# A change to a kernel

A Trainium2 kernel in raw Bass. Each change is traced through the code before it is run; then its result is given, and at the end why.

## The inputs

From the reference program:

~~~python
D_MODEL = 1024
BATCH = 1
SEQ = 256
DEPTH = 2
CHUNK = 64
EPS = 1e-6
ROPE_BASE = 10000.0
RET_HEADS = 4
RET_DIM = 128
RET_VDIM = 128
ATT_HEADS = 8
ATT_DIM = 64
ATT_LEFT_CHUNKS = 8
REL_CLIP = 128
REL_SIZE = CHUNK - 1 + REL_CLIP + 1
SB_HEADS = 16
SB_DIM = 64
SB_BLOCK = 128
N_EXPERTS = 16
N_GROUPS = 4
TOP_K = 2
D_EXPERT = 512
N_EVEN = (DEPTH + 1) // 2
N_ODD = DEPTH // 2
RET_W = RET_HEADS * RET_DIM
RET_VW = RET_HEADS * RET_VDIM
ATT_W = ATT_HEADS * ATT_DIM
EVEN_IN = 2 * RET_W + 2 * RET_VW + 3 * ATT_W
EVEN_MIX = RET_VW + ATT_W
EVEN_SPLITS = (RET_W, 2 * RET_W, 2 * RET_W + RET_VW, 2 * RET_W + 2 * RET_VW,
               2 * RET_W + 2 * RET_VW + ATT_W, 2 * RET_W + 2 * RET_VW + 2 * ATT_W)
SB_W = SB_HEADS * SB_DIM
ODD_IN = 3 * SB_W
HEAD_DIM = 64
N_A_LAYERS = DEPTH // 2
N_B_LAYERS = DEPTH - N_A_LAYERS
MEM_LEN = 256
MEM_HEADS = 4
MEM_W = MEM_HEADS * HEAD_DIM
RWKV_HEADS = (D_MODEL - MEM_W) // HEAD_DIM
RWKV_W = RWKV_HEADS * HEAD_DIM
BLOCK = 128
def setup_inputs(seed=0):
    out = dict(first_inputs(seed))
    for name, value in second_inputs(seed + 1).items():
        if name != "x":
            out[name + "_2"] = value
    return out
def setup_inputs(seed=0):
    import zlib
    import numpy as np
    out = dict(_drawn_inputs(seed))
    spreads = {}
    factors = {'att_q_norm_g': 8.0,
     'att_k_norm_g': 3.64,
     'ffn_pre_norm_2': 4.765,
     'mix_norm_2': 3.517,
     'ffn_post_norm_2': 5.769,
     'mem_norm_2': 8.0,
     'mem_q_norm_2': 8.0,
     'mem_k_norm_2': 8.0,
     'a_w_up_2': 5.368,
     'a_a0_2': 3.176,
     'a_kk_scale_2': 64.0,
     'a_k_a_2': 6.016,
     'a_lnx_g_2': 52.633,
     'a_lnx_b_2': 64.0,
     'b_q_norm_2': 8.0,
     'kv_norm_2': 22.355,
     'kv_k_norm_2': 21.697,
     'rel_bias_2': 17.36}
    for name, (base, spread) in spreads.items():
        noise = np.random.default_rng([zlib.crc32(name.encode()), seed]).standard_normal(out[name].shape)
        drawn = base * np.exp(spread * noise) if base else spread * noise
        out[name] = __import__('jax').numpy.asarray(drawn.astype(out[name].dtype))
    for name, factor in factors.items():
        out[name] = (out[name] * factor).astype(out[name].dtype)
    return out
~~~

## The kernel

This version passes the check below. Parts that the changes do not touch are left out, as marked.

~~~python
from contextlib import ExitStack
import math
import numpy as np
import concourse.bass as bass
from concourse import mybir
F32 = mybir.dt.float32
F32R = mybir.dt.float32r
BF16 = mybir.dt.bfloat16
U32 = mybir.dt.uint32
I32 = mybir.dt.int32
ALU = mybir.AluOpType
ACT = mybir.ActivationFunctionType
AX = mybir.AxisListType
P = 128
T = 256
NT = T // P
D = 1024
KD = D // P
# ... lines 19 to 40 left out
ADA_W = 6 * D
# ... lines 42 to 175 left out
def plan():
# ... lines 177 to 180 left out
    p.gemm("even_out", D)
    p.moe("moe0", ("egate", MOD_AT + 6, 0), ("mod_rows", 5))
    p.gemm("odd_in", ODD_W, feat=range(4))
    p.gemm("odd_out", D)
# ... lines 185 to 189 left out
    p.gemm("a_out", D)
# ... lines 191 to 194 left out
    p.gemm("b_q", D)
    p.gemm("b_out", D, deep=4)
# ... lines 197 to 209 left out
HT, XN, PROJ, ROWS, WORK = 0, 2048, 4096, 11264, 15360
# ... lines 211 to 219 left out
def squares(nm):
    if nm == "n_pre1":
        return []
    if nm not in STREAMED:
        return [(t, 0, D, 0, None) for t in range(NT)]
    src = NORM_OF[nm]
    kind, at, new = X_STEPS[src], X_BASE[src], ("x_new", X_NEW[src])
    if kind == "tokens":
        return [(0, 0, D, 0, ("x_piece", at + 2)), (1, 0, 512, 0, ("x_piece", at + 3)), (1, 512, D, 1, new)]
    if kind == "halves":
        return [(0, 0, 512, 0, ("x_piece", at + 1)), (1, 0, 512, 0, ("x_piece", at + 2)),
                (0, 512, D, 1, ("x_piece", at + 3)), (1, 512, D, 1, new)]
    return [(0, 0, 512, 0, ("x_piece", at + 1)), (1, 0, 512, 0, ("x_piece", at + 1)),
            (0, 512, D, 1, ("x_piece", at + 2)), (1, 512, D, 1, new)]
# ... lines 234 to 241 left out
def build(nc, a, out):
    ctx = ExitStack()
    with ctx:
# ... lines 245 to 247 left out
        def sem(name):
            if name not in sems:
                sems[name] = ctx.enter_context(nc.semaphore(name))
            return sems[name]
# ... lines 252 to 260 left out
        x = sb("x", [P, NT, D])
# ... lines 262 to 276 left out
        def view(off, *dims):
            n = int(np.prod(dims))
            v = pool[:, off:off + n]
            if len(dims) == 2:
                return v.rearrange("p (a b) -> p a b", a=dims[0])
            if len(dims) == 3:
                return v.rearrange("p (a b c) -> p a b c", a=dims[0], b=dims[1])
            return v
        off = 0
        K = {}
        for nm, w in (("ident", 128), ("ones", 128), ("neg_from", 128), ("neg_ones", 128), ("chunk_incl", 128),
                      ("head_ones", 128), ("head_cols", 2), ("lower", 16), ("head_slide", 22)):
# ... lines 289 to 291 left out
        hT = view(HT, KD, T)
        xn = view(XN, NT, D)
        acc = view(PROJ, ADA_W)
        acc_0 = [view(PROJ, PIECE), view(ROWS, PIECE), view(ROWS + PIECE, PIECE)]
        grow = [[view(ROWS + 2048 * l + 1024 * j, D) for j in range(2)] for l in range(2)]
# ... lines 297 to 316 left out
        memx = view(ROWS, NT, D)
# ... lines 318 to 326 left out
        for g_, nm in SPLIT_OF.items():
# ... lines 328 to 331 left out
            return bank(NORM_BANK[nm] + k % 4)[:, T * (k // 4):T * (k // 4) + T]
        proj_e = view(PROJ, NT, EVEN_W)
        decay_t = view(WORK, 4, 384)
        rope_c = view(WORK + 1536, NT, 64)
        rope_s = view(WORK + 1664, NT, 64)
        att_ban = view(WORK + 1792, 384)
        qk_t = view(WORK + 2176, 8, T)
        ret_s = view(WORK + 4224, 2, 384)
        att_p = view(WORK + 4992, 2, 768)
        att_pt = view(WORK + 6528, 768)
        anti = view(WORK + 7296, P)
        rot_a = view(WORK + 4992, 2, 512)
        rot_b = view(WORK + 6016, 2, 512)
        def bias_att(h, t):
            o = HT + 384 * h if h < 5 else ROWS + 2048 + 384 * (h - 5)
            return view(o, P) if t == 0 else view(o + P, T)
        qf = view(PROJ, KD, T)
        kf = view(PROJ + 2048, KD, T)
        v_o = view(PROJ + 4096, NT, D)
        SBW = WORK
        sb_abs = [view(SBW + 1536 * i, 384) for i in range(2)]
        sb_sp = [view(SBW + 1536 * i + 384, 384) for i in range(2)]
        sb_a = [view(SBW + 1536 * i + 768, 384) for i in range(2)]
        sb_zero = view(SBW + 3072, P)
        comb_b = view(WORK, 4, T)
        sel = view(WORK + 1024, NT, 384)
        sel_t = view(WORK + 1792, 3, T)
        small = view(WORK + 2560, 1024)
        route = view(WORK + 3584, 160)
        slot_no, rank_no, member_no = route[:, 0:P], route[:, P:P + 16], route[:, P + 16:P + 32]
        slots_a, slots_b = view(HT, KD, T), view(PROJ + ADA_W, KD, P)
        y_slots = [view(XN, D), view(XN + D, D), view(WORK, D)]
        hid = [view(WORK + 4096, 2, HC), view(WORK + 4608, 2, HC)]
        comb_t = view(WORK + 5120, T)[0:NE, :]
        ada1 = [view(WORK + 6144 + ADA_PART * i, ADA_PART) for i in range(2)]
        rt = view(WORK + 5376, 512)
        rt_sc, comb_tok = rt[:, 0:32], rt[:, 448:480]
        mem_kt = view(ROWS + 3072, 2, T)
        mem_v = view(ROWS + 3584, NT, 256)
        mem_kv = view(WORK, NT, 512)
        q_mem_a = view(PROJ + 5120, NT, 256)
        F = view(PROJ, SHIFT_TILES, T)
        sh_tmp = [view(PROJ + 5632 + 260 * i, 260) for i in range(4)]
        W = [view(WORK + 1536 * i, 6, T) for i in range(6)]
        Wf = [view(WORK + 1536 * i, 1536) for i in range(6)]
        Fr, Fk, Fv = F[:, 0:6, :], F[:, 6:12, :], F[:, 12:18, :]
        rw_reset = view(XN + D, T)
        rk_cols = view(XN + D + T, 6, 2)
        ka_rest = view(XN + D + T + 12, 6)
        q_mem_t = view(PROJ + 5632, 2, T)
        mem_p = view(PROJ + 6144, 2, T)
        mem_pt = view(PROJ + 6656, T)
        e_up, e_down = view(ROWS, 1536), view(ROWS + 1536, 6, T)
        key_norm = W[5][0:12, 0, :]
        head_spread = view(ROWS, 768)[0:12]
        v_tok, b_tok, k_tok = (view(WORK + 1536 * i, NT, 768) for i in range(3))
        TT = pool[:, ROWS:ROWS + 1536].rearrange("p (i m n) -> p i m n", i=6, m=4)
        U = view(WORK + 6144, NT, 768)
        gate = view(HT, NT, 768)
        kk_tok = xn[:, :, 0:768]
        t_lt = [[view(PROJ + 3072 + 512 * r + 256 * s_, 4, CHUNK) for s_ in range(2)] for r in range(2)]
        t_t = [view(PROJ + 4096 + 256 * s_, 4, CHUNK) for s_ in range(2)]
        t_x = [view(PROJ + 4608 + 256 * s_, 4, CHUNK) for s_ in range(2)]
        t_m = [view(PROJ + 5120 + 256 * s_, 4, CHUNK) for s_ in range(2)]
        turn = pool[:, ROWS + 1536:ROWS + 3840].rearrange("p (w c n) -> p w c n", w=2, c=3)
        neg_g = [view(PROJ + 5632 + 512 * r, NT, P) for r in range(2)]
        neg_h = [view(PROJ + 5888 + 512 * r, NT, P) for r in range(2)]
        out_m = [
            pool[:, WORK + 4608 + 512 * r:WORK + 5120 + 512 * r].rearrange("p (e w t n) -> p e w t n", e=2, w=2, t=NT)
            for r in range(2)]
        state = pool[:, WORK + 7680:WORK + 8832].rearrange("p (c i n) -> p c i n", c=3, i=6)
        y_r = xn[:, :, 0:768]
        yc = view(WORK + 4608, NT, 768)
        y_add = rwkv_par[:, 0:1536].rearrange("p (t n) -> p t n", t=NT)
        kd_t = view(PROJ, 6, T)
        v_d = view(PROJ + 1536, NT, 768)
        kd = view(WORK, NT, 768)
        q_d = view(PROJ + 3072, NT, D)
        qd_t = view(PROJ + 5120, 8, T)
        def bias_dil(g, h, t):
            o = WORK + 384 * (4 * g + h)
            return view(o, P) if t == 0 else view(o + P, T)
        def job(kind, h, t):
            half = slice(64 * (h % 2), 64 * (h % 2) + 64)
            qs = slice(P * t, P * t + P)
            if kind == "att":
                n = P * (t + 1)
                return ([dict(q=qk_t[half, h // 2, qs], k=qk_t[half, 4 + h // 2, 0:n], n=n,
                              bias=bias_att(h, t),
                              v=[proj_e[:, kt, 3072 + 64 * h:3136 + 64 * h] for kt in range(t + 1)])],
                        xn[:, t, 512 + 64 * h:576 + 64 * h])
            if kind in ("mem0", "mem1"):
                q = q_mem_t[half, h // 2, qs] if kind == "mem0" else qd_t[half, 6 + h // 2, qs]
                o = xn[:, t, 768 + 64 * h:832 + 64 * h] if kind == "mem0" else \
                    xn[:, t, 256 + 64 * h:320 + 64 * h]
                return ([dict(q=q, k=mem_kt[half, h // 2, :], n=T, bias=None,
# ... lines 428 to 600 left out
                    pl.tensor_tensor(b_, b_, att_ban[:, 0:P] if t == 0 else att_ban[:, P:384], ALU.add)\
                      .then_inc(sem("bias_banned"), 1)
            pl.wait_ge(sem("x_new"), 1)
            pl.dma_start(acc, a["c_zero"].partition_broadcast(P)).then_inc(sem("ada_b_in"), 16)
            pl.dma_start(route, a["c_route"]).then_inc(sem("route_in"), 16)
            pl.wait_ge(sem("ada_b_in"), 64)
            pl.dma_start(acc[0:1, :], a["ada_b"][1:2, :]).then_inc(sem("ada_b_in"), 16)
            ada_1 = a["ada_w"][1].rearrange("(p t) (q n) -> p t q n", t=KD, q=4)
            pl.dma_start(ada1[0], ada_1[:, 0, 0, :]).then_inc(sem("ada1_landed0"), 16)
            for n in range(1, ADA_PARTS):
                if n > 1:
                    pl.wait_ge(sem("ada1_used"), n - 1)
                pl.dma_start(ada1[n % 2], ada_1[:, n // 4, n % 4, :]).then_inc(sem(f"ada1_landed{n % 2}"), 16)
            pl.wait_ge(sem("x_new"), 3)
            pl.dma_start(route, a["c_route"]).then_inc(sem("route_in"), 16)
            pl.wait_ge(sem("x_new"), 4)
            pl.dma_start(memx, a["mem_2"].rearrange("a (t p) d -> p (a t) d", p=P)).then_inc(sem("mem_in"), 16)
            pl.wait_ge(sem("norm_T"), 8 * (NORMS.index("n_mix0") + 1))
            pl.dma_start(rw_reset, a["c_reset"]).then_inc(sem("reset_in"), 16)
            pl.wait_ge(sem("x_new"), 7)
            pl.dma_start(memx, a["mem_2"].rearrange("a (t p) d -> p (a t) d", p=P)).then_inc(sem("mem_in"), 16)
            pl.wait_ge(sem("x_new"), 8)
            pl.wait_ge(sem("heads_ok"), 5)
            pl.wait_ge(sem("w_used"), PL.done_at[PL.gemms["b_q"]["base"]])
            for g in range(3):
                for h in range(4):
                    for t in range(NT):
                        toeplitz(bias_dil(g, h, t), 8 + 4 * g + h, t).then_inc(sem("bias_in"), 16)
            pl.dma_start(anti, a["c_anti"]).then_inc(sem("bias_in"), 16)
        def flat(v):
            return v if len(v.shape) == 2 else v.rearrange("p a b -> p (a b)")
        def blocks_tok(src, tiles, dst):
            s = [src(j, t) for j in range(tiles) for t in range(NT)]
            return [(s[4 * b:4 * b + 4], dst(2 * b, min(2, tiles - 2 * b))) for b in range(-(-tiles // 2))]
        def blocks_feat(srcv, dst):
            s = [srcv[:, i, P * t:P * t + P] for t in range(NT) for i in range(6)]
            return [(s[4 * b:4 * b + 4], dst[:, 512 * b:512 * b + 512]) for b in range(3)]
        def into(v):
            return lambda j, n: flat(v[:, j:j + n, :])
        TRS = {
            "ret_qk": blocks_tok(lambda j, t: proj_e[:, t, P * j:P * j + P], 8, into(qk_t)),
            "att_qk": blocks_tok(lambda j, t: proj_e[:, t, 2048 + P * j:2048 + P * j + P], 8, into(qk_t)),
            "even_mix": blocks_tok(lambda j, t: xn[:, t, P * j:P * j + P], 8, into(hT)),
            "odd_mix": blocks_tok(lambda j, t: xn[:, t, P * j:P * j + P], 8, into(hT)),
# ... lines 645 to 654 stand in the diff
            "dil_q": blocks_tok(lambda j, t: q_d[:, t, P * j:P * j + P], 8, into(qd_t)),
            "b_mix": blocks_tok(lambda j, t: xn[:, t, P * j:P * j + P], 4, into(hT)),
        }
        TR_BASE, n = {}, 0
        for nm, bl in TRS.items():
            TR_BASE[nm] = n
            n += len(bl)
        def tr_counts(nm):
            e = TR_BASE[nm] + len(TRS[nm])
            return (e + 1) // 2, e // 2
        @block.tensor
        def _(pe):
            def transposes(nm, *ready):
                for r in ready:
                    pe.wait_ge(sem(r[0]), r[1])
                for i, (srcs, _) in enumerate(TRS[nm]):
                    B = TR_BASE[nm] + i
                    e = B - 4
                    if e >= 0:
                        pe.wait_ge(sem("tr_act" if e % 2 == 0 else "tr_dve"), e // 2 + 1)
                    for k, src in enumerate(srcs):
                        m = pe.transpose(bank(4 + B % 4)[:, P * k:P * k + P], src, ident)
                    m.then_inc(sem("tr_done"), 1)
            def transposed(nm):
                na, nd = tr_counts(nm)
                if na > 0:
                    pe.wait_ge(sem("tr_act"), na)
                if nd > 0:
                    pe.wait_ge(sem("tr_dve"), nd)
            def norm(nm):
                n = NORMS.index(nm)
                for t in range(NT):
                    pe.wait_ge(sem("norm_xn"), 2 * n + t + 1)
                    for k in range(KD):
                        if nm.startswith("n_moe") and t == NT - 1 and k >= 4:
                            pe.wait_ge(sem("norm_dve" if k % 2 else "norm_act"), 4 * SHIFTED.index(nm) + (k - 4) // 2 + 1)
                        elif nm != "n_even" and t == NT - 1 and k >= 4:
                            pe.wait_ge(sem("h_split_lo"), SPLIT_BASE[nm] + k - 3)
                        m = pe.matmul(norm_ps(nm, k)[:, P * t:P * t + P], NSRC[nm][:, t, P * k:P * k + P], norm_diag[:, t, :],
                                      start=True, stop=True)
                        if t == NT - 1:
                            m.then_inc(sem("norm_T"), 1)
                if nm == "n_even":
                    pe.wait_ge(sem("ada_used"), KD)
# ... lines 699 to 740 left out
            def swiglu(nm):
# ... lines 742 to 758 left out
                def down(c):
# ... lines 760 to 762 left out
                    wh, wl = (w[:, (U0 + n) % 3, :].rearrange("p (k n) -> p k n", n=D) for w in (w_hi, w_lo))
# ... lines 764 to 822 left out
            def modulation(columns, rows):
# ... lines 824 to 826 left out
                for j in columns:
                    for k in range(KD):
                        m = pe.matmul(bank(4)[:, KD * j + k:KD * j + k + 1], sums(D * (0, 1, 3, 4)[j] + P * k, P),
                                      K["ones"][:, 0:1], start=True, stop=True)
                m.then_inc(sem("mod_cols"), 1)
                for j in rows:
                    for h in range(2):
                        m = pe.matmul(bank(2 * j + h), K["ones"], sums(D * (2, 5)[j] + 512 * h, 512),
# ... lines 835 to 837 left out
            def modulation_1(n):
                if n == 0:
                    pe.wait_ge(sem("ada1_used"), ADA_PARTS)
                    pe.wait_ge(sem("wide_in"), 1)
                    for j in range(4):
                        for k in range(KD):
                            m = pe.matmul(bank(3)[:, KD * j + k:KD * j + k + 1],
                                          acc[:, D * (0, 1, 3, 4)[j] + P * k:D * (0, 1, 3, 4)[j] + P * k + P],
                                          K["ones"][:, 0:1], start=True, stop=True)
                    m.then_inc(sem("mod_cols"), 1)
                else:
# ... lines 849 to 853 left out
                    pe.matmul(bank(3), K["ones"], acc[:, D * (2, 5)[j] + 512 * h:D * (2, 5)[j] + 512 * h + 512],
# ... lines 855 to 875 left out
            for h in range(5):
# ... lines 877 to 883 left out
                if h >= 1:
# ... lines 885 to 889 left out
                    v = proj_e[:, :, D + P * g:D + P * g + P]
# ... lines 891 to 924 left out
            def moe(nm):
# ... lines 926 to 957 left out
                def wide_down(c):
# ... lines 959 to 961 left out
                    wh, wl = halves(n, D)
# ... lines 963 to 1031 left out
                def turn(e):
# ... lines 1033 to 1037 left out
                    for f in range(4):
                        m = pe.transpose(bank(2)[:, P * f:P * f + P], flat(hid[e % 2])[:, P * f:P * f + P], ident)
                    m.then_inc(sem("hid_turned"), 1)
                def expert_down(e):
# ... lines 1042 to 1045 left out
                    for half in range(2):
                        n = at["edown", e, half]
                        pe.wait_ge(sem("w_lo"), U0 + n + 1)
                        wh, wl = halves(n, D)
# ... lines 1050 to 1141 left out
            router(1)
            moe("moe1")
            norm("n_pre0")
            swiglu("pre0")
            norm("n_mem0")
            gemm("mem0")
            transposes("mem0_k", ("heads_ok", 2))
            norm("n_mix0")
            gemm("a_in")
            pe.wait_ge(sem("shift_mixed"), SHIFT_TILES)
            for e in moved("a_in", 5):
                pe.wait_ge(sem(e[0]), e[1])
            pe.wait_ge(sem("rwkv_in"), 96)
            par = rwkv_par
            pe.wait_ge(sem("rw_low"), 2)
            for i in range(6):
                o = slice(T * (i % 2), T * (i % 2) + T)
                m = pe.matmul(bank(i // 2)[:, o], par[0:64, P * i:P * i + P], F[0:64, 18, :], start=True, stop=True)
                m_a = pe.matmul(bank(3 + i // 2)[:, o], par[64:P, P * i:P * i + P], F[64:P, 18, :], start=True, stop=True)
            m.then_inc(sem("rw_up_ps"), 1)
            m_a.then_inc(sem("rw_up_ps"), 1)
            pe.wait_ge(sem("rw_low"), 3)
            for i in range(6):
                m = pe.matmul(bank(6)[0:12, 0:T], K["head_slide"][:, 10 - 2 * i:22 - 2 * i], W[4][:, i, :], start=i == 0,
                              stop=i == 5)
            m.then_inc(sem("rw_ss_ps"), 1)
            for n in range(6):
                t, s = n // 3, n % 3
                if n == 2:
                    pe.wait_ge(sem("rw_sig"), 1)
                m = pe.matmul(bank((7, 0, 1)[n // 2])[:, T * (n % 2):T * (n % 2) + T], F[:, 19, P * t:P * t + P],
                              par[:, 768 + T * s:768 + T * s + T], start=True, stop=True)
            m.then_inc(sem("rw_up_ps"), 1)
            def key_norms(pairs):
                for i in pairs:
                    m = pe.matmul(bank((1, 3, 5)[i // 2])[:, T * (i % 2):T * (i % 2) + T], head_spread[:, P * i:P * i + P], key_norm,
                                  start=True, stop=True)
                m.then_inc(sem("rw_ss_ps"), 1)
            pe.wait_ge(sem("rw_sig"), 2)
            pe.wait_ge(sem("rw_gate"), 1)
            pe.wait_ge(sem("rw_kkn"), 1)
            key_norms(range(4))
            transposes("mem0_q", ("heads_ok", 3))
            transposed("mem0_q")
# ... lines 1186 to 1202 stand in the diff
            def chunk_products(g, banks, left, right):
                for s in range(2):
                    for t in range(NT):
                        for q in range(2):
                            tk, o = slice(P * t + 64 * q, P * t + 64 * q + 64), P * s + 64 * t
                            for e in range(2):
                                m = pe.matmul(bank(banks[e])[halves[q], o:o + 64], left[halves[e], 2 * g + s, tk],
                                              right[halves[e], 2 * g + s, tk], start=True, stop=True)
                                m_last[e] = m
            m_last = [None, None]
            def first_level(g):
                for s in range(2):
                    pe.matmul(bank(2 + 2 * s)[:, 0:T], ident, four_eye, start=True, stop=False, skip_group_check=True)
                chunk_products(g, (0, 1), W[3], W[5])
                for m in m_last:
                    m.then_inc(sem("rw_x_ps"), 1)
            def later(g):
                chunk_products(g, (6, 7), W[5], W[3])
                for m in m_last:
                    m.then_inc(sem("rw_l_ps"), 1)
            later(0)
            first_level(0)
            for g in range(3):
                for l in range(6):
                    for s in range(2):
                        i = 2 * g + s
                        pe.wait_ge(sem("rw_x"), 12 * g + 2 * l + s + 1)
                        if l > 0:
                            pe.wait_ge(sem(f"rw_tt{s}"), 6 * g + l)
                        if l == 0:
                            pe.matmul(bank(2 + 2 * s)[:, 0:T], ident, flat(t_x[s]), start=False, stop=False,
                                      skip_group_check=True).then_inc(sem("rw_t_ps"), 1)
                        elif l < 5:
                            for m4 in range(4):
                                for hq in halves:
                                    m = pe.matmul(bank(2 + 2 * s)[hq, 64 * m4:64 * m4 + 64], TT[hq, i, m4, :],
                                                  t_x[s][hq, m4, :], start=False, stop=l == 4, skip_group_check=True)
                                    m_last[hq.start // 64] = m
                            for m in m_last:
                                m.then_inc(sem("rw_t_ps"), 1)
                        if l == 0:
                            if g > 0:
                                pe.wait_ge(sem(f"rw_tt{s}"), 6 * g)
                            pe.matmul(bank(3 + 2 * s)[:, 0:T], ident, four_eye, start=True, stop=False,
# ... lines 1247 to 1267 left out
                    if l == 0:
                        chunk_products(g, (6, 7), Fk, W[3])
# ... lines 1270 to 1296 left out
            for i in range(7):
                if i < 6:
                    if i > 0:
                        pe.wait_ge(sem("rw_bk"), i)
                    for w, left in enumerate((W[5], Fk)):
# ... lines 1302 to 1312 left out
                    for m4 in range(4):
                        t, o = m4 % 2, 128 * i + 64 * (m4 // 2)
                        for w, right in enumerate((kk_tok, U)):
# ... lines 1316 to 1321 left out
                if i >= 1:
# ... lines 1323 to 1325 left out
                    if j > 0:
                        pe.wait_ge(sem("rw_b"), j)
# ... lines 1328 to 1363 left out
            pe.wait_ge(sem("rw_b"), 6)
            pe.wait_ge(sem("rw_r"), 6)
            pe.wait_ge(sem("pe_rows"), 2)
            for c in range(1, 4):
# ... lines 1368 to 1372 left out
                if c < 3:
                    pe.matmul(bank(3 + c)[:, 0:384], ident, flat(state[:, c - 1]), start=False, stop=False,
# ... lines 1375 to 1419 left out
        def _(act):
            done = [0]
            def step(ins):
                done[0] += 1
                ins.then_inc(sem("act_step"), 1)
                act.wait_ge(sem("act_step"), done[0])
            def norm(nm):
# ... lines 1427 to 1441 left out
                for i, (t, lo, hi, half, after) in enumerate(SQ[nm]):
# ... lines 1443 to 1446 left out
                    if t not in [q[0] for q in SQ[nm][i + 1:]]:
# ... lines 1448 to 1450 left out
                        act.activation(rstd[:, t:t + 1], ss[:, 2 * t + half:2 * t + half + 1], ACT.Sqrt, scale=1.0 / D,
# ... lines 1452 to 1477 left out
            def gemm(nm, last=None):
# ... lines 1479 to 1482 left out
                for c in range(g["n"]):
# ... lines 1484 to 1495 left out
                    elif kind == "feat":
                        act.activation(flat(dst[:, 0:2, :]), ps, ACT.Copy,
# ... lines 1498 to 1512 left out
            def transposes(nm):
                for i, (srcs, dst) in enumerate(TRS[nm]):
                    B = TR_BASE[nm] + i
                    if B % 2 == 0:
                        act.wait_ge(sem("tr_done"), B + 1)
                        src = bank(4 + B % 4)[:, 0:P * len(srcs)]
                        act.activation(dst, src if len(dst.shape) == 2 else src.rearrange("p (t n) -> p t n", t=NT),
                                       ACT.Copy).then_inc(sem("tr_act"), 1)
# ... lines 1521 to 1539 left out
            def swiglu(nm, beside=None):
# ... lines 1541 to 1546 left out
                for c in range(FFN_CHUNKS):
# ... lines 1548 to 1550 left out
                    act.activation(flat(hid[c % 2]), bank(4 + 2 * (c % 2)), ACT.Silu).then_inc(sem("silu_done"), 1)
# ... lines 1552 to 1613 left out
            def router(layer):
# ... lines 1615 to 1617 left out
                act.activation(flat(comb_b[:, 0:2, :]), bank(6), ACT.Copy).then_inc(sem("comb_act"), 1)
            def moe(nm, norm_nm):
# ... lines 1620 to 1632 left out
                for c in range(WIDE):
# ... lines 1634 to 1636 left out
                    act.activation(flat(hid[c % 2]), bank(4), ACT.Silu).then_inc(sem("silu_done"), 1)
                    if c == 0:
                        split(3)
                        act.wait_ge(sem("sel_T_ps"), 2 * layer + 1)
                        act.activation(flat(sel_t[:, 0:2, :]), bank(6), ACT.Copy).then_inc(sem("side_act"), 1)
# ... lines 1642 to 1656 left out
                def turned(e):
                    act.wait_ge(sem("hid_turned"), SPARSE * layer + e + 1)
                    act.activation(flat(hid_hi[:, e % 2]), bank(2), ACT.Copy).then_inc(sem("hid_round"), 1)
                slots(0)
                slots(1)
                for e in range(SPARSE):
# ... lines 1663 to 1675 left out
                    act.activation(flat(hid[e % 2]), bank(4), ACT.Silu).then_inc(sem("silu_done"), 1)
# ... lines 1677 to 1717 left out
            heads(2)
            transposes("mem0_k")
            split_piece("a_in", 0, 0)
            split_piece("a_in", 1, 1)
            norm("n_mix0")
            def low_parts():
                act.wait_ge(sem("shift_mixed"), SHIFT_TILES)
                act.activation(F[0:64, 18, :], F[0:64, 18, :], ACT.Tanh).then_inc(sem("rw_low"), 1)
                act.activation(F[:, 19, :], F[:, 19, :], ACT.Sigmoid).then_inc(sem("rw_low"), 1)
                for i in range(6):
                    m = act.activation(W[4][:, i, :], Fk[:, i, :], ACT.Square, scale=rcols[:, 32 + i:33 + i])
                m.then_inc(sem("rw_low"), 1)
            gemm("a_in", low_parts)
            act.wait_ge(sem("rw_up_ps"), 2)
            for i in range(6):
                m = act.activation(W[0][:, i, :], bank(i // 2)[:, T * (i % 2):T * (i % 2) + T], ACT.Sigmoid,
                                   bias=rcols[:, 20 + i:21 + i])
            m.then_inc(sem("rw_sig"), 1)
            for i in range(6):
                m = act.activation(W[1][:, i, :], bank(3 + i // 2)[:, T * (i % 2):T * (i % 2) + T], ACT.Sigmoid,
                                   bias=rcols[:, 26 + i:27 + i])
            m.then_inc(sem("rw_sig"), 1)
            heads(3)
            act.wait_ge(sem("rw_ss"), 2)
            act.activation(key_norm, key_norm, ACT.Sqrt).then_inc(sem("rw_kkn"), 1)
            act.wait_ge(sem("rw_up_ps"), 3)
            for n in range(3):
                m = act.activation(flat(gate)[:, 512 * n:512 * n + 512], bank((7, 0, 1)[n]), ACT.Copy)
            m.then_inc(sem("rw_gate"), 1)
            act.wait_ge(sem("rw_sig"), 2)
            act.wait_ge(sem("rw_ss_ps"), 1)
            for i in range(6):
                m = act.activation(W[4][:, i, :], W[1][:, i, :], ACT.Identity, scale=rcols[:, 38 + i:39 + i],
                                   bias=ka_rest[:, i:i + 1])
            m.then_inc(sem("rw_sig"), 1)
            transposes("mem0_q")
            def decays(j):
                if j == 2:
                    act.wait_ge(sem("rw_prev"), 1)
                    act.activation(Wf[0], Wf[0], ACT.Exp, scale=-DECAY).then_inc(sem("rw_dec"), 1)
                elif j == 4:
                    act.wait_ge(sem("rw_ss_ps"), 3)
                    act.activation(e_up, Wf[2], ACT.Exp, scale=DECAY).then_inc(sem("rw_dec"), 1)
# ... lines 1761 to 1767 stand in the diff
                act.wait_ge(sem("rw_l_ps"), 4 * g + 2)
                for s in range(2):
                    act.activation(t_lt[g % 2][s].rearrange("p (e t) n -> p e (t n)", e=2),
                                   psum[:, 6:8, P * s:P * s + P], ACT.Copy).then_inc(sem("rw_lt"), 1)
            later(0)
            for g in range(3):
                for l in range(6):
                    for s in range(2):
                        i = 2 * g + s
                        if l < 5:
                            act.wait_ge(sem("rw_t_ps"), TPS[g, l, s])
                            act.activation(flat(t_t[s]), bank(2 + 2 * s)[:, 0:T], ACT.Copy).then_inc(sem("rw_t"), 1)
                        if s == 1:
                            act.wait_ge(sem("rw_tt_ps"), 24 * g + 4 * l + 4)
                            act.activation(flat(TT[:, i]), bank(5)[:, 0:T], ACT.Copy).then_inc(sem("rw_tt1"), 1)
                    if l == 3:
                        for s in range(2):
                            i = 2 * g + s
                            act.wait_ge(sem("rw_u_ps"), 2 * i + 2)
                            act.activation(U[:, :, P * i:P * i + P].rearrange("p t (e n) -> p t e n", e=2),
                                           bank(6 + s)[:, 0:T].rearrange("p (e t n) -> p t e n", e=2, t=NT), ACT.Copy)\
                               .then_inc(sem("rw_u"), 1)
                    if l == 5 and g < 2:
                        later(g + 1)
            for i in range(7):
                if i < 6:
                    act.wait_ge(sem("rw_gh_ps"), 2 * i + 2)
                    src = bank(3).rearrange("p (e t w n) -> p w t e n", e=2, t=NT, w=2)
                    for w, dst in enumerate((neg_g[i % 2], neg_h[i % 2])):
                        m = act.activation(dst.rearrange("p t (e n) -> p t e n", e=2), src[:, w], ACT.Copy, scale=-1.0)
                    m.then_inc(sem("rw_gh"), 1)
                if i >= 1:
                    j = i - 1
                    act.wait_ge(sem("rw_turn_ps"), 2 * j + 2)
                    act.wait_ge(sem("rw_r"), j + 1)
                    cols = slice(64 * j, 64 * j + 64)
                    act.activation(turn[:, :, 0:3:2, cols], bank(6)[:, 0:T].rearrange("p (w c n) -> p w c n", w=2, c=2),
                                   ACT.Copy)
                    act.activation(turn[:, :, 1, cols], bank(7)[:, 0:T].rearrange("p (w n) -> p w n", w=2)[:, :, 0:64],
                                   ACT.Copy).then_inc(sem("rw_b"), 1)
                if i == 4:
                    split_piece("a_out", 0, 0)
            for t in range(NT):
# ... lines 1811 to 1857 left out
        def _(dve):
            done = [0]
            def step(ins):
                done[0] += 1
                ins.then_inc(sem("dve_step"), 1)
                dve.wait_ge(sem("dve_step"), done[0])
            def norm(nm):
                n = NORMS.index(nm)
                def first_part(t):
                    mine = [i for i, q in enumerate(SQ[nm]) if q[0] == t]
                    if len(mine) == 2:
                        dve.wait_ge(sem("norm_ss"), SQ_BASE[nm] + mine[0] + 1)
                        dve.tensor_scalar(var[:, t:t + 1], ss[:, 2 * t:2 * t + 1], 1.0 / D, EPS, ALU.mult, ALU.add)\
# ... lines 1871 to 1912 left out
            def gemm(nm, then=None):
# ... lines 1914 to 1917 left out
                for c in range(g["n"]):
# ... lines 1919 to 1929 left out
                    elif kind == "feat":
                        dve.tensor_scalar(flat(dst[:, 2:4, :]), ps, 0.125 if c < 2 else 1.0, None, ALU.mult)\
# ... lines 1932 to 1965 left out
            def transposes(nm):
                for i, (srcs, dst) in enumerate(TRS[nm]):
                    B = TR_BASE[nm] + i
                    if B % 2 == 1:
                        dve.wait_ge(sem("tr_done"), B + 1)
                        src = bank(4 + B % 4)[:, 0:P * len(srcs)]
                        dve.tensor_copy(dst, src if len(dst.shape) == 2 else src.rearrange("p (t n) -> p t n", t=NT))\
                           .then_inc(sem("tr_dve"), 1)
            def heads(n, parts, width, gains, between=None):
                col = 0
                for v in parts:
                    H = v.shape[1]
                    sq = pool[:, XN:XN + H * width].rearrange("p (h d) -> p h d", h=H) if n > 1 else \
# ... lines 1979 to 2039 left out
            def swiglu(nm, then=None, beside=None):
# ... lines 2041 to 2046 left out
                def product(c):
# ... lines 2048 to 2050 left out
                    dve.tensor_tensor(flat(h), flat(h), bank(5 + 2 * (c % 2)), ALU.mult).then_inc(sem("hid_prod"), 1)
                    dve.wait_ge(sem("hid_prod"), P0 + c + 1)
                    dve.tensor_copy(flat(hid_hi[:, c % 2]), flat(h)).then_inc(sem("hid_round"), 1)
                    dve.wait_ge(sem("hid_round"), G0 + c + 1)
                    dve.tensor_tensor(flat(hid_lo[:, c % 2]), flat(h), flat(hid_hi[:, c % 2]).bitcast(F32), ALU.subtract)\
# ... lines 2056 to 2161 left out
            def router(layer):
# ... lines 2163 to 2241 left out
                dve.tensor_copy(flat(comb_b[:, 2:4, :]), bank(7)).then_inc(sem("comb_dve"), 1)
            comb_slots = small[:, 288:300]
            def moe(nm, norm_nm, then):
# ... lines 2245 to 2249 left out
                def product(c):
# ... lines 2251 to 2253 left out
                    dve.tensor_tensor(flat(h), flat(h), bank(5), ALU.mult).then_inc(sem("hid_prod"), 1)
# ... lines 2255 to 2260 left out
                    dve.tensor_copy(flat(hid_hi[:, c % 2]), flat(h)).then_inc(sem("hid_round"), 1)
                    dve.wait_ge(sem("hid_round"), G0 + c + 1)
                    dve.tensor_tensor(flat(hid_lo[:, c % 2]), flat(h), flat(hid_hi[:, c % 2]).bitcast(F32), ALU.subtract)\
# ... lines 2264 to 2306 left out
                def turned(e):
                    i = WIDE + e
                    dve.wait_ge(sem("hid_round"), G0 + i + 1)
                    dve.tensor_tensor(flat(hid_lo[:, e % 2]), bank(2), flat(hid_hi[:, e % 2]).bitcast(F32), ALU.subtract)\
# ... lines 2311 to 2322 left out
                for e in range(SPARSE):
# ... lines 2324 to 2346 left out
                    dve.scalar_tensor_tensor(out=flat(hid[e % 2]), in0=flat(hid[e % 2]), scalar=comb_slots[:, e:e + 1],
# ... lines 2348 to 2428 left out
            dve.wait_ge(sem("shift_mixed"), SHIFT_TILES)
            dve.wait_ge(sem("rwkv_in"), 96)
            par = rwkv_par
            for e in moved("a_in", 5):
                dve.wait_ge(sem(e[0]), e[1])
            mq = [q_mem_a[:, t, :].rearrange("p (h d) -> p h d", h=4) for t in range(NT)]
            dve.wait_ge(sem("norm_T"), 8 * (NORMS.index("n_mix0") + 1))
            def scans(pairs):
                for i in pairs:
                    m = dve.tensor_tensor_scan(W[2][:, i, :], rw_reset, W[0][:, i, :], 0.0, ALU.mult, ALU.add)
                step(m)
            def key_sums():
                dve.wait_ge(sem("rw_ss_ps"), 1)
                dve.tensor_scalar(key_norm, bank(6)[0:12, 0:T], 1e-24, None, ALU.max).then_inc(sem("rw_ss"), 1)
                dve.wait_ge(sem("rw_ss"), 1)
                dve.reciprocal(key_norm, key_norm).then_inc(sem("rw_ss"), 1)
                dve.wait_ge(sem("rw_sig"), 1)
                dve.wait_ge(sem("reset_in"), 16)
                scans(range(2))
            dve.tensor_scalar(ka_rest, rcols[:, 38:44], -1.0, 1.0, ALU.mult, ALU.add)
            dve.tensor_copy(head_spread.rearrange("p (h n) -> p h n", h=12), bc(ident[0:12, 0:12].unsqueeze(2), [12, 12, 64]))
            dve.tensor_tensor(rk_cols, bc(rcols[:, 44:50].unsqueeze(2), [P, 6, 2]),
                              bc(K["head_cols"].unsqueeze(1), [P, 6, 2]), ALU.mult)
            heads(3, mq, 64, [(0, 4, 2, 0.125)], key_sums)
            dve.memset(tiny[:, 160:161], 0.0).then_inc(sem("heads_ok"), 1)
            transposes("mem0_q")
            def prepare(j):
                if j < 2:
                    scans((2 * j + 2, 2 * j + 3))
                elif j == 2:
                    dve.tensor_tensor(Wf[0], Wf[2], Wf[0], ALU.subtract).then_inc(sem("rw_prev"), 1)
                elif j < 5:
                    dve.wait_ge(sem("rw_ss_ps"), j - 1)
                    for i in range(4) if j == 3 else range(4, 6):
                        m = dve.scalar_tensor_tensor(
                            out=W[3][:, i, :], in0=Fk[:, i, :], scalar=rcols[:, 32 + i:33 + i],
                            in1=bank((1, 3, 5)[i // 2])[:, T * (i % 2):T * (i % 2) + T], op0=ALU.mult, op1=ALU.mult)
                    step(m)
                elif j == 5:
                    dve.wait_ge(sem("rw_sig"), 3)
                    step(dve.tensor_tensor(flat(Fk), flat(Fk), Wf[4], ALU.mult))
                elif j == 6:
                    dve.tensor_tensor(Wf[4], flat(Fr), flat(Fk), ALU.mult).then_inc(sem("rw_rk"), 1)
                elif j == 7:
# ... lines 2473 to 2492 stand in the diff
                return v.rearrange("p (m n) -> p m n", n=CHUNK)
            def over(mask, *dims):
                for _ in dims:
                    mask = mask.unsqueeze(1)
                return bc(mask, [P, *dims, CHUNK])
            for g in range(3):
                for l in range(6):
                    for s in range(2):
                        if l == 0:
                            dve.wait_ge(sem("rw_x_ps"), 22 * g + 2)
                            src = psum[:, 0:2, P * s:P * s + P].rearrange("p e (t n) -> p e t n", t=NT)
                            dst, mask = t_x[s].rearrange("p (e t) n -> p e t n", e=2), over(levels[:, 0, :], 2, NT)
                        else:
                            dve.wait_ge(sem("rw_x_ps"), 22 * g + 4 * l + 2 * s)
                            src, dst, mask = tiles(bank(s)[:, 0:T]), t_x[s], over(levels[:, l, :], 4)
                        dve.tensor_tensor(dst, src, mask, ALU.mult).then_inc(sem("rw_x"), 1)
                    dve.wait_ge(sem("rw_tt_ps"), 24 * g + 4 * l + 2)
                    dve.tensor_copy(flat(TT[:, 2 * g]), bank(3)[:, 0:T]).then_inc(sem("rw_tt0"), 1)
                    if l == 1:
                        dve.wait_ge(sem("rw_l_ps"), 4 * g + 4)
                        for s in range(2):
                            src = psum[:, 6:8, P * s:P * s + P].rearrange("p e (t n) -> p e t n", t=NT)
                            dve.tensor_tensor(t_m[s].rearrange("p (e t) n -> p e t n", e=2), src, over(strict, 2, NT),
                                              ALU.mult).then_inc(sem("rw_m"), 1)
            dve.wait_ge(sem("rw_gate"), 1)
            for i in range(7):
                if i < 6:
                    dve.wait_ge(sem("rw_bk_ps"), 2 * i + 2)
                    dve.tensor_tensor(out_m[i % 2].rearrange("p e w t n -> p e (w t) n"),
                                      psum[:, 4:6, 0:T].rearrange("p e (m n) -> p e m n", m=4), over(inc, 2, 4), ALU.mult)\
                       .then_inc(sem("rw_bk"), 1)
                if i >= 1:
                    dve.wait_ge(sem("rw_turn_ps"), 2 * i)
                    r_t = Fr[:, i - 1, :].rearrange("p (t q n) -> p q t n", t=NT, q=2)
                    dve.tensor_tensor(r_t, r_t, psum[:, 6:8, 256:384].rearrange("p q (t n) -> p q t n", t=NT), ALU.add)\
                       .then_inc(sem("rw_r"), 1)
                if i < 2:
                    step(dve.tensor_tensor(y_add[:, i, :].rearrange("p (h d) -> p h d", h=12),
                                           v_tok[:, i, :].rearrange("p (h d) -> p h d", h=12),
                                           bc(bonus[:, 12 * i:12 * i + 12].unsqueeze(2), [P, 12, 64]), ALU.mult))
                elif i < 4:
                    t = i - 2
                    step(dve.tensor_tensor(y_add[:, t, :], y_add[:, t, :], par[:, 2304:3072], ALU.add))
# ... lines 2536 to 2540 left out
            dve.wait_ge(sem("rw_b"), 6)
# ... lines 2542 to 2613 left out
def kernel(**inputs):
# ... lines 2615 to 2636 left out
    out = nc.dram_tensor("out_x", (1, T, D), F32, kind="ExternalOutput").ap()
# ... lines 2638 to 2640 left out
~~~

## The check

Each version is built for the chip and then run in the instruction-level simulator with its race detector on. The run must end, and the outputs must be finite and agree with the reference within bounds. A version can fail by a data race, a semaphore race, a deadlock, NaN or inf, wrong values, a read of memory that it has not written, or a refusal by the build. The simulator fills memory that was never written with NaN and refuses most reads of bytes that still belong to an earlier tile.

## Change 1, to the kernel above

~~~diff
--- before.py
+++ after.py
@@ -645,10 +645,10 @@
             "mem0_k": blocks_tok(lambda j, t: mem_kv[:, t, P * j:P * j + P], 2, into(mem_kt)),
             "mem0_q": blocks_tok(lambda j, t: q_mem_a[:, t, P * j:P * j + P], 2, into(q_mem_t)),
             "rw_v": blocks_feat(Fv, flat(v_tok)),
+            "rw_kk": [([W[3][:, i, P * t:P * t + P] for t in range(NT) for i in (2 * b, 2 * b + 1)],
+                       kk_tok[:, :, T * b:T * b + T]) for b in range(3)],
             "rw_b": blocks_feat(W[5], flat(b_tok)),
             "rw_k": blocks_feat(Fk, flat(k_tok)),
-            "rw_kk": [([W[3][:, i, P * t:P * t + P] for t in range(NT) for i in (2 * b, 2 * b + 1)],
-                       kk_tok[:, :, T * b:T * b + T]) for b in range(3)],
             "a_mix": blocks_tok(lambda j, t: xn[:, t, P * j:P * j + P], 8, into(hT)),
             "kd": blocks_tok(lambda j, t: kd[:, t, P * j:P * j + P], 6, into(kd_t)),
             "mem1_k": blocks_tok(lambda j, t: mem_kv[:, t, P * j:P * j + P], 2, into(mem_kt)),
@@ -1186,17 +1186,18 @@
             key_norms(range(4, 6))
             attention("mem0")
             pe.wait_ge(sem("att_o"), 24)
+            transposes("rw_v", ("rw_scaled", 1))
+            transposes("rw_kk")
             pe.wait_ge(sem("rw_rk"), 1)
             for t in range(NT):
                 for i in range(6):
                     m = pe.matmul(bank(0)[:, 12 * t + 2 * i:12 * t + 2 * i + 2], W[4][:, i, P * t:P * t + P],
                                   rk_cols[:, i, :], start=True, stop=True)
             m.then_inc(sem("rw_bonus_ps"), 1)
-            transposes("rw_v", ("rw_scaled", 1))
-            transposes("rw_b")
-            transposes("rw_k")
-            transposes("rw_kk")
-            transposed("rw_kk")
+            transposes("rw_b", ("rw_scaled", 2))
+            transposes("rw_k", ("rw_scaled", 3))
+            pe.wait_ge(sem("rw_scaled"), 4)
+            transposed("rw_k")
             halves = [slice(64 * e, 64 * e + 64) for e in range(2)]
             eye = par[:, 3584:3648]
             four_eye = eye.unsqueeze(1).to_broadcast([P, 4, CHUNK])
@@ -1761,7 +1762,7 @@
                 elif j == 6:
                     act.activation(flat(e_down), Wf[2], ACT.Exp, scale=-DECAY).then_inc(sem("rw_dec"), 1)
             attention("mem0", decays)
-            for nm in ("rw_v", "rw_b", "rw_k", "rw_kk"):
+            for nm in ("rw_v", "rw_kk", "rw_b", "rw_k"):
                 transposes(nm)
             halves = [slice(64 * e, 64 * e + 64) for e in range(2)]
             def later(g):
@@ -2473,20 +2474,21 @@
                     step(dve.tensor_tensor(Wf[1], Wf[1], Wf[3], ALU.mult))
                 elif j == 8:
                     dve.wait_ge(sem("rw_dec"), 1)
-                    dve.tensor_tensor(Wf[3], Wf[3], Wf[0], ALU.mult)
+                    dve.tensor_tensor(Wf[3], Wf[3], Wf[0], ALU.mult).then_inc(sem("rw_scaled"), 1)
             attention("mem0", prepare)
             dve.wait_ge(sem("rw_dec"), 2)
-            dve.tensor_tensor(Wf[5], Wf[1], e_up, ALU.mult)
-            dve.tensor_tensor(flat(Fk), flat(Fk), e_up, ALU.mult)
+            dve.tensor_tensor(Wf[5], Wf[1], e_up, ALU.mult).then_inc(sem("rw_scaled"), 1)
+            transposes("rw_v")
+            dve.tensor_tensor(flat(Fk), flat(Fk), e_up, ALU.mult).then_inc(sem("rw_scaled"), 1)
+            transposes("rw_kk")
             dve.wait_ge(sem("rw_dec"), 3)
             dve.tensor_tensor(flat(Fr), flat(Fr), flat(e_down), ALU.mult)
+            transposes("rw_b")
             for c in range(4):
                 m = dve.tensor_copy(pend[:, :, c:c + 1], e_down[:, :, 64 * c + 63:64 * c + 64])
-            step(m)
             dve.wait_ge(sem("rw_bonus_ps"), 1)
             dve.tensor_copy(bonus, bank(0)[:, 0:24]).then_inc(sem("rw_scaled"), 1)
-            for nm in ("rw_v", "rw_b", "rw_k", "rw_kk"):
-                transposes(nm)
+            transposes("rw_k")
             levels = par[:, 3072:3456].rearrange("p (l n) -> p l n", l=6)
             strict, inc = par[:, 3456:3520], par[:, 3520:3584]
             def tiles(v):
~~~

### Trace

1. Hunks in the diff's order.
   - `TRS`: `rw_kk` moves from after `rw_k` to between `rw_v` and `rw_b`. This renumbers blocks, PSUM banks 4 to 7 and the ACT/DVE parity.
   - PE: `rw_v` and `rw_kk` are issued before the bonus matmuls (bank 0, `W[4]`, `rk_cols`). `rw_b` and `rw_k` follow with waits `rw_scaled` 2 and 3, then a wait for 4 and `transposed("rw_k")`.
   - ACT: evacuation order becomes `rw_v, rw_kk, rw_b, rw_k`.
   - DVE: `rw_scaled` now rises four times: at `j == 8` (`Wf[3]`), at `Wf[5]`, at `Fk` and at the `bonus` copy. The transposes are interleaved, and `step(m)` after the `pend` copies goes.

2. Block numbers. `ret_qk`, `att_qk`, `even_mix` and `odd_mix` give 4 blocks each (16), `mem0_k` 1 and `mem0_q` 1. So `rw_v` is B 18 to 20, `rw_kk` 21 to 23, `rw_b` 24 to 26 and `rw_k` 27 to 29; `a_mix` stays at 30. ACT takes 18, 20, 22, 24, 26, 28 and DVE takes 19, 21, 23, 25, 27, 29. Every engine follows the new order. `tr_counts("rw_k")` has e = 30, giving 15 and 15, which covers all four groups. The numbering closes.

3. Can the new waits form a cycle? PE at B = 18 needs `rw_scaled` 1, which DVE gives at `j == 8`, inside `attention("mem0", prepare)`. Its `rw_dec` 1 comes from ACT at `j == 2`.
   - First trip: B = 19 needs B 15 evacuated, which is old `odd_mix` work.
   - Middle: B = 22 needs `tr_act` at 18//2+1 = 10, ACT's block 18. B = 23 needs `tr_dve` 10, DVE's block 19, done in `transposes("rw_v")` after `rw_scaled` 2 with no wait on the bonus.
   - Bonus matmuls: `rw_rk` 1 came at `j == 6`.
   - B = 25 needs DVE block 21 and B = 27 needs block 23, both from `transposes("rw_kk")`, which DVE runs before its wait on `rw_bonus_ps`.
   - Last: B = 29 needs `tr_dve` 13, block 25, done in `transposes("rw_b")`. `rw_scaled` 4 follows `rw_bonus_ps`, already issued by PE.
   No cycle in the printed lines.

4. Is `rw_scaled` ambiguous? All four increments are on DVE instructions in one strict FIFO queue, in the order `Wf[3]`, `Wf[5]`, `Fk`, `bonus`. The waits 1, 2, 3 and 4 each name one of them. That closes.

5. Sources against the new waits. `rw_v` reads `Fv`, not altered by the scaling lines. `rw_kk` reads `W[3]`, whose last write is the `j == 8` line carrying increment 1. `rw_b` reads `W[5]` under wait 2, and `rw_k` reads `Fk` under wait 3. All covered.

6. Destinations, one by one. `v_tok` is `view(WORK + 0, NT, 768)`, the bytes of `Wf[0]`. The last printed reader is `Wf[3] * Wf[0]` at `j == 8`, which carries `rw_scaled` 1, and PE waits for it before `tr_done` of B = 18. Closed. `b_tok` is `Wf[1]`; its reader `Wf[5] = Wf[1] * e_up` carries increment 2, before B = 24. Closed. `k_tok` is `Wf[2]`; its last printed readers are ACT's `e_up` and `e_down` exponentials. ACT issues them ahead of its block 24, whose `tr_act` 13 PE awaits before B = 28, so ACT's wait on `tr_done` 29 covers them for block 28, and DVE waits `rw_dec` 3 before B = 27. Closed.

7. `kk_tok` is `xn[:, :, 0:768]`. With XN = 2048 and D = 1024, row t = 1 covers pool columns 3072 to 3839. What else lives there? `rw_reset = view(XN + D, T)` is 3072 to 3327, `rk_cols = view(XN + D + T, 6, 2)` is 3328 to 3339, and `ka_rest` is 3340 to 3345. All three lie inside row 1 of `kk_tok`.
   - `rw_reset` is read by DVE's scans, up to `j == 1`, each closed by `step(m)`, long before increment 1.
   - `ka_rest` is read by ACT before `rw_sig` 3, which DVE awaits at `j == 5`, before increment 1. Both close.
   - `rk_cols` is read by PE in the bonus loop: `pe.matmul(bank(0)[...], W[4][:, i, P * t:P * t + P], rk_cols[:, i, :], ...)`.

8. Question: does anything hold the write over `rk_cols` until those matmuls have read it? `rw_kk` block b = 1 has destination `kk_tok[:, :, 256:512]`; for t = 1 that is pool columns 3328 to 3583, which holds all 12 columns of `rk_cols`. It is B = 22, even, so ACT writes it: `act.wait_ge(sem("tr_done"), B + 1)`, here 23, then the activation into `dst` with `tr_act`. `tr_done` 23 is posted by the last transpose of B = 22. PE then issues B = 23, passes the `rw_rk` wait and starts 12 bonus matmuls. ACT's write needs only `tr_done` 23 and never awaits `rw_bonus_ps`. PE does not await block 22's `tr_act` before the bonus loop either; that wait comes only at B = 26, after the loop.

9. In the old order, the bonus matmuls with `rw_bonus_ps` preceded the DVE `bonus` copy, which gave the only `rw_scaled`, which PE awaited before any `rw_v` transpose. So every `kk_tok` write lay after the bonus read. The new order removes that chain for `rw_kk`. The Trainium overview states that engines run in parallel and synchronize only through semaphores, so PE reading and ACT writing these bytes are unordered.

10. If ACT wins, `rk_cols` holds transposed `W[3]` values and `bonus` is finite but wrong, which would reach `y_add`. The outcome depends on timing, yet the missing order does not: no semaphore path joins the two accesses in either direction.

11. Remaining places. Bank 0 is still read by DVE under `rw_bonus_ps`. Banks 4 to 7 carry the transposes after `att_o` 24, and the key-norm read of bank 5 at `j == 4` precedes increment 1. The `pend` copies lose their `step`, but their reader is not among the printed lines; those copies precede the `bonus` increment in DVE's FIFO.

12. Weighing: no cycle, legal operands, clean semaphore counts. The one fault is the write-after-read on `rk_cols` from ACT's block 22 (`kk_tok[:, :, 256:512]`) against PE's bonus matmuls. A race detector should meet it on any schedule, ahead of a value comparison. The forecast is a data race, with wrong values as the lesser alternative.

Verdict before the run: it fails with a data race (chance of passing: 3 in 100).

### Result

The version failed with a data race.

~~~text
RaceCondition: Single-core race (core 0)
WRITE(pool) without proper synchronization with prior op READ(pool) which is PE instruction #7414, but this WRITE is only synchronized with PE instructions through #7403.
Prior Instruction I-9870 :  PE Matmult out=[dt.float32@psum_set+12:[[4096, 128], [1, 2]]] in=[dt.float32@pool_set+3328:[[24576, 128], [1, 2]], dt.float32@pool_set+21632:[[24576, 128], [1, 128]]] start_tensor_calc=True stop_tensor_calc=True tile_size=(128, 128) tile_position=(0, 0) 
Current Instruction I-18438 : ACT Activation wait:S[tr_done]>=23 out=[dt.float32@pool_set+2304:[[24576, 128], [1024, 2], [1, 256]]] in=[dt.float32@psum_set+3072:[[4096, 128], [1, 512]], 0, 1, 0] func=ActivationFunctionType.Copy  update:S[tr_act]++1
~~~

## Trying a fix

Step 8 found it: the prior read at `pool_set+3328` is `rk_cols`; the ACT write from `pool_set+2304`, stride 1024, under `tr_done` 23 is block 22. Issuing the bonus loop between `rw_v` and `rw_kk` puts its reads ahead of `tr_done` 22 to 24, without another semaphore.

~~~diff
--- before.py
+++ after.py
@@ -1188,5 +1188,4 @@
             pe.wait_ge(sem("att_o"), 24)
             transposes("rw_v", ("rw_scaled", 1))
-            transposes("rw_kk")
             pe.wait_ge(sem("rw_rk"), 1)
             for t in range(NT):
@@ -1195,4 +1194,5 @@
                                   rk_cols[:, i, :], start=True, stop=True)
             m.then_inc(sem("rw_bonus_ps"), 1)
+            transposes("rw_kk")
             transposes("rw_b", ("rw_scaled", 2))
             transposes("rw_k", ("rw_scaled", 3))
~~~

Matmuls complete in issue order, so `tr_done` 23 now covers all bonus reads before ACT writes block 22. Block numbers and every count stay. The bonus loop needs only `rw_rk`, given at `j == 6`, before `rw_scaled` 1, so no cycle arises. The remaining risk is a hidden fault: `rw_scaled` 1 now precedes the tail of `attention`, whose left-out lines may still use banks 4 to 7. That looks likely covered by `att_o` 24. Chance of passing: 85 in 100.

The patched version passed the check.

The pass confirms the cause and the new order in the simulator; the patched version was not run on a chip. The patch cures the fault: block 22's write now waits, through `tr_done`, for the bonus reads. It gives up one part of the change, issuing `rw_kk` before the bonus loop. Blocks 21 and 23 miss `rk_cols`, so no other printed place needs mending. The forecast's remark on the tail of `attention` guessed at left-out lines.

## Why change 1 failed

The deciding rule is in the overview of the Trainium skill: engines run in parallel and synchronize only through semaphores. Before the change, the bonus loop stood ahead of the `rw_kk` transposes in PE's queue, so their `tr_done` counts already put its reads before the `kk_tok` writes; the chain through `rw_bonus_ps`, the DVE `bonus` copy and PE's wait on `rw_scaled` ordered them a second time. A chip is exposed too, since PE can stall at block 23 on DVE's block 19 while ACT writes block 22; that was not run.

The trace in hindsight. The forecast was right, and steps 7 and 8 decided it: they found the shared columns and saw that ACT waits for `tr_done` 23 alone. Step 9 names the old chain correctly, though the patched version orders the two accesses without it.

The patched version keeps the new block numbers and the four `rw_scaled` increments, so its pass bears out steps 2 and 4 for the simulator. It also ran to the end, but with the bonus loop ahead of `rw_kk`, so it tests step 3's order only in part.

Step 11's remark on the `pend` copies rested on a reader in left-out lines; the patched version drops the same `step` and passes. The "legal operands" of step 12 had no step behind it, and the passing build answers it.

To carry over. When a PE block that writes through another engine's evacuation is moved ahead of matmuls, lay its destination's column range against every operand that those matmuls read, and where they overlap find the wait that puts those reads before the evacuation's write.
